# A change to a kernel

A Trainium2 kernel in Tile for eight cores. Each change is traced through the code before it is run; then its result is given, and at the end why.

## The inputs

From the reference program:

~~~python
D_MODEL = 1024
BATCH = 1
SEQ = 1024
DEPTH = 1
N_META = 16
HEAD_DIM = 64
CONV_WIDTH = D_MODEL // 4
CONV_HEADS = CONV_WIDTH // HEAD_DIM
CONV_K = 3
POOL_WIDTH = D_MODEL // 4
POOL_WINDOWS = (2, 4, 8, 16)
N_POOL_GROUPS = len(POOL_WINDOWS)
PG = POOL_WIDTH // N_POOL_GROUPS
ATTN_WIDTH = D_MODEL // 2
ATTN_HEADS = ATTN_WIDTH // HEAD_DIM
MIX_WIDTH = CONV_WIDTH + POOL_WIDTH + ATTN_WIDTH
IN_WIDTH = 3 * CONV_WIDTH + POOL_WIDTH + 3 * ATTN_WIDTH
D_FF = 4 * D_MODEL
Q_BLOCK = 128
EPS = 1e-6
SPLITS = (CONV_WIDTH, 2 * CONV_WIDTH, 3 * CONV_WIDTH,
          3 * CONV_WIDTH + POOL_WIDTH,
          3 * CONV_WIDTH + POOL_WIDTH + ATTN_WIDTH,
          3 * CONV_WIDTH + POOL_WIDTH + 2 * ATTN_WIDTH)
kernel_name = "hybrid_conv_pool_stickbreak_trunk"
_drawn_inputs = setup_float32
def setup_float32(seed: int = 0) -> dict:
    key = jax.random.key(0)
    ks = jax.random.split(key, 12)
    f32 = jnp.float32
    nrm = lambda k, s: jax.random.normal(k, s, f32)
    return {
        "x": nrm(ks[0], (BATCH, SEQ, D_MODEL)),
        "meta_tokens": nrm(ks[1], (N_META, D_MODEL)),
        "g_mix": 1.0 + 0.02 * nrm(ks[2], (DEPTH, D_MODEL)),
        "w_in": nrm(ks[3], (DEPTH, D_MODEL, IN_WIDTH)) * D_MODEL ** -0.5,
        "w_conv": nrm(ks[4], (DEPTH, CONV_K, CONV_WIDTH)) * CONV_K ** -0.5,
        "w_pool": nrm(ks[5], (DEPTH, N_POOL_GROUPS, PG, PG)) * PG ** -0.5,
        "pool_scale": 1.0 + 0.02 * nrm(ks[6], (DEPTH, POOL_WIDTH)),
        "w_out": nrm(ks[7], (DEPTH, MIX_WIDTH, D_MODEL)) * MIX_WIDTH ** -0.5,
        "g_mlp": 1.0 + 0.02 * nrm(ks[8], (DEPTH, D_MODEL)),
        "w_up": nrm(ks[9], (DEPTH, D_MODEL, D_FF)) * D_MODEL ** -0.5,
        "w_down": nrm(ks[10], (DEPTH, D_FF, D_MODEL)) * D_FF ** -0.5,
        "g_final": 1.0 + 0.02 * nrm(ks[11], (D_MODEL,)),
    }
def setup_float32(seed=0):
    import zlib
    import numpy as np
    out = dict(_drawn_inputs(seed))
    spreads = {}
    factors = {'meta_tokens': 2.744,
     'g_mix': 2.988,
     'pool_scale': 31.506,
     'g_mlp': 13.403,
     'g_final': 7.973}
    for name, (base, spread) in spreads.items():
        noise = np.random.default_rng([zlib.crc32(name.encode()), seed]).standard_normal(out[name].shape)
        drawn = base * np.exp(spread * noise) if base else spread * noise
        out[name] = __import__('jax').numpy.asarray(drawn.astype(out[name].dtype))
    for name, factor in factors.items():
        out[name] = (out[name] * factor).astype(out[name].dtype)
    return out
def setup_inputs():
    return {k: jnp.asarray(v).astype(jnp.bfloat16) for k, v in setup_float32(0).items()}
~~~

## The kernel

This version passes the check below.

~~~python
from contextlib import ExitStack
import numpy as np
import concourse.bass as bass
from concourse import mybir
from concourse.libnrt import PhysicalAddress, logical_to_physical_core_id
from concourse.masks import make_identity
from concourse.replica_groups import get_dma_mask_from_physical
F32 = mybir.dt.float32
BF = mybir.dt.bfloat16
AF = mybir.ActivationFunctionType
ALU = mybir.AluOpType
ET = mybir.EngineType
EPS = 1e-6
GROUP = [list(range(8))]
def input_shard_spec():
    return {
        "w_up": (None, None, "hbm"),
        "w_down": (None, None, "hbm"),
        "w_out": (None, None, "hbm"),
        "g_mlp": (None, "hbm"),
        "pool_scale": (None, "hbm"),
        "w_conv": (None, None, "hbm"),
        "w_pool": (None, "hbm", None, None),
        "g_final": ("hbm",),
    }
def target(arm, rank):
    logical = arm.logical - arm.logical % 8 + rank
    phys = logical_to_physical_core_id(logical, arm.node_id_4)
    mask = get_dma_mask_from_physical(arm.pa.phys, phys)
    return PhysicalAddress.from_phys(phys, node_id=arm.node_id_4), mask
def pieces_of(m):
    n = -(-(16 + 128 * m) // 512)
    base, extra = divmod(m, n)
    sizes = [base + (1 if j >= n - extra else 0) for j in range(n)]
    cuts, at = [], 0
    for s in sizes:
        cuts.append((at, at + s))
        at += s
    return cuts
def kernel(tc, ins, outs):
    nc = tc.nc
    x, meta, w_in = ins["x"], ins["meta_tokens"], ins["w_in"]
    w_up, w_down, w_out = ins["w_up"], ins["w_down"], ins["w_out"]
    out = outs[0]
    V, S, G, T, Y = nc.vector, nc.scalar, nc.gpsimd, nc.tensor, nc.sync
    pid = Y.partition_id()
    par = Y.snap(pid % 2)
    opar = Y.snap(1 - par)
    pair = Y.snap(pid // 2)
    pid_v = V.partition_id()
    xcol = V.snap((pid_v % 2) * 512)
    pid_g = G.partition_id()
    win_g = G.snap((pid_g // 2) * 1024)
    pid_s = S.partition_id()
    win_s = S.snap((pid_s // 2) * 1024)
    coef = np.zeros((2, 128, 4), np.float32)
    for p in range(2):
        for half in range(2):
            w = (2, 4, 8, 16)[2 * p + half]
            coef[p, 64 * half : 64 * half + 64] = (w >= 4, w >= 8, w >= 16, 1.0 / w)
    coef_d = nc.inline_tensor(coef.reshape(256, 4))
    es = ExitStack()
    sb = es.enter_context(tc.sbuf_pool(name="sb", bufs=1))
    ring2 = es.enter_context(tc.sbuf_pool(name="ring2", bufs=2))
    ring3 = es.enter_context(tc.sbuf_pool(name="ring3", bufs=3))
    xpool = es.enter_context(tc.sbuf_pool(name="xp", bufs=5))
    xT = sb.tile([128, 9, 8, 128], BF, name="xT")
    yr = [sb.tile([128, 8, 64], BF, name=f"yr{t}") for t in range(2)]
    ycp_o = sb.tile([128, 2, 2, 128], BF, name="ycp_o")
    hT_o = [sb.tile([128, 4, 128], BF, name=f"hT_o{t}") for t in range(2)]
    hs_o = sb.tile([128, 2], F32, name="hs_o")
    mT_o = [[sb.tile([128, 8, 128], BF, name=f"mT_o{t}{i}") for i in range(2)] for t in range(2)]
    og = [
        sb.tile([128, 8, n + 1], mybir.dt.int32, name=f"og{i}") for i, n in enumerate((256, 128, 80, 48))
    ]
    with es, tc.collective(
        replica_groups=GROUP,
        shared_outs=[
            xT[:, 5:9], yr[0][:], yr[1][:], ycp_o[:], hT_o[0][:], hT_o[1][:], hs_o[:],
            *[m[:] for mt in mT_o for m in mt], *[o[:] for o in og],
        ],
        sems=15,
    ) as cc, tc.manual_schedule():
        S_X, S_A2A, S_YCP, S_H, S_HS, S_M, S_G = 0, 1, 3, 4, 6, 7, 11
        def pair_send(dst, src, sem):
            for arm in tc.SwitchCoreId([ET.Pool]):
                pa, mask = target(arm, (arm.logical % 8) ^ 1)
                cc.remote_dma(
                    dst, src, remote_sem=cc.sems[sem], pid=pa.pnc, routing_id=pa.rid, dma_engine_mask=mask
                )
                cc.wait_inc(cc.sems[sem], bin(mask).count("1"), acquire=[dst])
        recent = []
        def load(dst, src, paced=True):
            i = Y.dma_start(out=dst, in_=src)
            if paced and len(recent) >= 3:
                tc.add_manual_dep(
                    i.ins, recent[-3].ins.name,
                    mybir.DependencyInfo(mybir.DependencyClass.Sync, mybir.DependencyReason.DATA),
                    reason="pace",
                )
            recent.append(i)
            return i
        warm = sb.tile([1, 1], F32, name="warm")
        V.memset(warm[:], 0.0)
        xts = []
        def load_x(i):
            t_ = xpool.tile([128, 1024], BF, name="xt")
            load(t_[:], x[0, 128 * i : 128 * i + 128, :], False)
            xts.append(t_)
        load_x(0)
        S.activation(warm[:], warm[:], AF.Sigmoid)
        pg = sb.tile([8, 128], BF, name="pg")
        xm = sb.tile([16, 1024], BF, name="xm")
        S.dma_start(out=pg[:], in_=ins["g_mix"][0].rearrange("(a b) -> a b", b=128))
        S.dma_start(out=xm[:], in_=meta[:, :])
        ident = sb.tile([128, 128], BF, name="ident")
        make_identity(nc, ident[:])
        wblk = sb.tile([128, 128], BF, name="wblk")
        V.memset(wblk[:], 0.0)
        xo = sb.tile([128, 2, 512], BF, name="xo")
        xq = x[0].rearrange("(t q p) d -> q p t d", t=2, p=128)
        own = xpool.tile([128, 1024], BF, name="xt")
        load(own[:], xq[bass.ds(pair, 1), :, 1, :].rearrange("o p d -> (o p) d"), False)
        load_x(1)
        w_ina = w_in[0].rearrange("(a p) n -> p a n", p=128)
        wqkv = sb.tile([128, 8, 192], BF, name="wqkv")
        def load_w(c):
            load(wqkv[:, :, 64 * c : 64 * c + 64], w_ina[:, :, bass.ds(pid * 64 + (1024 + 512 * c), 64)], False)
        load_w(1)
        load_x(2)
        load_w(0)
        load_x(3)
        load_w(2)
        prow = sb.tile([8, 128], BF, name="prow")
        cf = sb.tile([128, 4], F32, name="cf")
        load(prow[5:8, :], ins["w_conv"][0], False)
        load(prow[4:5, :], ins["pool_scale"][:, :], False)
        load(cf[:], coef_d[:][bass.ds(par * 128, 128), :], False)
        for g in range(2):
            load(wblk[64 * g : 64 * g + 64, 64 * g : 64 * g + 64], ins["w_pool"][0, g], False)
        load(prow[0:4, :], ins["g_mlp"][0].rearrange("(a b) -> a b", b=128), False)
        wcp = [ring2.tile([128, 4, 512], BF, name="wcp") for _ in range(2)]
        for c in (2, 1, 0, 3):
            for h in range(2):
                load(
                    wcp[h][:, :, 128 * c : 128 * c + 128],
                    w_ina[:, 4 * h : 4 * h + 4, bass.ds(par * 128 + 256 * c, 128)],
                )
        load(xo[:], xq[bass.ds(pair, 1), :, :, bass.ds(par * 512, 512)].rearrange("o p t d -> (o p) t d"))
        wo = sb.tile([128, 8, 512], BF, name="wo")
        wor = w_out[0]
        for k, row in enumerate((par * 128, par * 128 + 256, opar * 128, opar * 128 + 256)):
            load(wo[:, k, :], wor[bass.ds(row, 128), :])
        for h in range(2):
            load(
                wo[:, 4 + 2 * h : 6 + 2 * h, :],
                wor[512 + 256 * h : 768 + 256 * h, :].rearrange("(a p) n -> p a n", p=128),
            )
        gf = sb.tile([128, 512], BF, name="gf")
        load(gf[:], ins["g_final"][0:512].partition_broadcast(128))
        wu = [sb.tile([128, 8, 512], BF, name=f"wu{i}") for i in range(4)]
        w_upa = w_up[0].rearrange("(a p) n -> p a n", p=128)
        for i in range(4):
            for half, p_ in ((0, par), (1, opar)):
                for q in range(2):
                    load(
                        wu[i][:, 4 * half + 2 * q : 4 * half + 2 * q + 2, :],
                        w_upa[:, bass.ds(p_ * 4 + 2 * q, 2), 512 * i : 512 * i + 512],
                    )
        w_dna = w_down[0].rearrange("(a p) n -> p a n", p=128)
        wd = []
        def load_wd(i, tile_):
            p_ = par if i < 4 else opar
            for q in range(2):
                load(
                    tile_[:, 1024 * q : 1024 * q + 1024].rearrange("p (a n) -> p a n", a=2),
                    w_dna[:, bass.ds(p_ * 16 + (4 * (i % 4) + 2 * q), 2), :],
                )
            wd.append(tile_)
        for i in range(4):
            load_wd(i, sb.tile([128, 2048], BF, name=f"wd{i}"))
        mask = sb.tile([128, 512], BF, name="mask")
        G.memset(mask[:], 0.0)
        G.affine_select(
            out=mask[:, 384:512], in_=mask[:, 384:512], pattern=[[-1, 128]], compare_op=ALU.is_gt, fill=1.0, base=0,
            channel_multiplier=1,
        )
        eps = sb.tile([128, 1], F32, name="eps")
        G.memset(eps[:], EPS)
        mhalf = sb.tile([128, 8], F32, name="mhalf")
        G.memset(mhalf[:], -0.5)
        VV = sb.tile([128, 9, 64], BF, name="VV")
        G.memset(VV[:, 0, :], 0.0)
        NB = 3
        aa = [sb.tile([128, 9 * 128], BF, name=f"aa{i}") for i in range(NB)]
        for a_ in aa:
            G.memset(a_[:, 16:128], 0.0)
        mm = es.enter_context(tc.psum_pool(name="mm", bufs=3))
        pt = es.enter_context(tc.psum_pool(name="pt", bufs=2))
        pz = es.enter_context(tc.psum_pool(name="pz", bufs=2))
        pv = es.enter_context(tc.psum_pool(name="pv", bufs=1))
        ss = sb.tile([128, 6], F32, name="ss")
        rs = sb.tile([128, 6], F32, name="rs")
        srcs = [xm, *xts, own]
        junks = []
        def stat(i):
            n = 16 if i == 0 else 128
            junk = sb.tile([128, 1024], BF, name="junk") if not junks else junks[0]
            junks.append(junk)
            S.activation(junk[0:n, :], srcs[i][0:n, :], AF.Square, accum_out=ss[0:n, i : i + 1])
        def rstd(i):
            n = 16 if i == 0 else 128
            G.tensor_scalar(rs[0:n, i : i + 1], ss[0:n, i : i + 1], 1.0 / 1024, EPS, ALU.mult, ALU.add)
            G.tensor_tensor(rs[0:n, i : i + 1], rs[0:n, i : i + 1], mhalf[0:n, 0:1], ALU.pow)
        xgs = sb.tile([128, 4, 128], BF, name="xgs")
        gm = sb.tile([128, 8], F32, name="gm")
        pc = sb.tile([128, 8], F32, name="pc")
        def params(dst, src):
            pc_p = pt.tile([128, 8], BF, name="tp")
            T.transpose(pc_p[:], src[:], ident[0:8, 0:8])
            V.tensor_copy(dst[:], pc_p[:])
        xns = {}
        tps = {}
        def scaled(i):
            n = 16 if i == 0 else 128
            xn = ring2.tile([128, 1024], BF, name="xn")
            if i == 5:
                V.tensor_scalar(xn[:, 0:512], own[:, bass.ds(xcol, 512)], rs[:, 5:6], None, ALU.mult)
            else:
                V.tensor_scalar(xn[0:n, :], srcs[i][0:n, :], rs[0:n, i : i + 1], None, ALU.mult)
            xns[i] = xn
        def transposed(i):
            n = 16 if i == 0 else 128
            tp = pt.tile([128, 8, 128], BF, name="tp")
            for k in range(4 if i == 5 else 8):
                T.transpose(tp[:, k, 0:n], xns[i][0:n, 128 * k : 128 * k + 128], ident[0:n, 0:n])
            tps[i] = tp
        def gained(i):
            n = 16 if i == 0 else 128
            if i == 5:
                V.tensor_copy(xgs[:], tps[i][:, 0:4, :])
            elif i in (2, 3):
                S.copy(xT[:, i, :, :], tps[i][:])
            else:
                V.tensor_copy(xT[:, i, :, 128 - n : 128], tps[i][:, :, 0:n])
        def scale_w(c0, c1):
            w_ = wqkv[:, :, c0:c1]
            V.tensor_tensor(w_, w_, gm[:].unsqueeze(2).broadcast_to([128, 8, c1 - c0]), ALU.mult)
        def scale_xw():
            for k in range(8):
                V.tensor_scalar(xw[:, k, 1], xw[:, k, 1], gm[:, k : k + 1], None, ALU.mult)
        def send_x():
            inc = cc.remote_dma_broadcast_einops(
                xT[:, 5:9].rearrange("p j (h k) t -> p (j h) (k t)", h=2), xgs[:].rearrange("p k t -> p (k t)"),
                remote_sem=cc.sems[S_X], repeat="R p f -> S p R f",
            )
            cc.wait_inc(cc.sems[S_X], inc, acquire=[xT[:, 5:9]])
        QT = sb.tile([64, 1024], BF, name="QT")
        KT = sb.tile([64, 1040], BF, name="KT")
        def project_meta():
            kp = mm.tile([128, 512], F32, name="mm")
            for k in range(8):
                T.matmul(
                    kp[0:64, 0:16], lhsT=wqkv[:, k, 64:128], rhs=xT[:, 0, k, 112:128],
                    start=(k == 0), stop=(k == 7),
                )
            for k in range(8):
                T.matmul(
                    kp[0:16, 64:128], lhsT=xT[:, 0, k, 112:128], rhs=wqkv[:, k, 128:192],
                    start=(k == 0), stop=(k == 7),
                )
            S.copy(KT[:, 0:16], kp[0:64, 0:16])
            S.copy(VV[0:16, 0, :], kp[0:16, 64:128])
        def project_qk(t0, nt):
            n = 128 * nt
            qk = mm.tile([128, 512], F32, name="mm")
            for k in range(8):
                T.matmul(
                    qk[:, 0:n].rearrange("p (t n) -> p t n", t=nt), lhsT=wqkv[:, k, 0:128],
                    rhs=xT[:, 1 + t0 : 1 + t0 + nt, k, :], start=(k == 0), stop=(k == 7),
                )
            S.copy(QT[:, 128 * t0 : 128 * t0 + n], qk[0:64, 0:n])
            V.tensor_copy(KT[:, 16 + 128 * t0 : 16 + 128 * t0 + n], qk[64:128, 0:n])
        def project_v(t0, nt):
            vp = mm.tile([128, 512], F32, name="mm")
            for t in range(nt):
                for k in range(8):
                    T.matmul(
                        vp[:, 64 * t : 64 * t + 64], lhsT=xT[:, 1 + t0 + t, k, :], rhs=wqkv[:, k, 128:192],
                        start=(k == 0), stop=(k == 7),
                    )
            S.copy(VV[:, 1 + t0 : 1 + t0 + nt, :].rearrange("p a b -> p (a b)"), vp[:, 0 : 64 * nt])
        ysrc = [sb.tile([128, 8, 64], BF, name=f"ysrc{t}") for t in range(2)]
        blocks = {}
        pieces = []
        for i in range(8):
            for b0, b1 in reversed(pieces_of(i + 1)):
                pieces.append((i, b0, b1))
        def stage_a(s):
            i, b0, b1 = pieces[s]
            diag = b1 == i + 1
            k0 = 0 if b0 == 0 else 16 + 128 * b0
            k1 = 16 + 128 * b1
            n = k1 - k0
            if diag:
                P_ = ring2.tile([128, 1041], F32, name="P")
                blocks[i] = P_
                V.memset(P_[:, k1 : k1 + 1], 1.0)
            P_ = blocks[i]
            a_ = aa[i % NB]
            z = pz.tile([128, 512], F32, name="z")
            T.matmul(z[:, 0:n], lhsT=QT[:, 128 * i : 128 * i + 128], rhs=KT[:, k0:k1], start=True, stop=True)
            p_ = ring2.tile([128, 512], F32, name="p")
            S.activation(p_[:, 0:n], z[:, 0:n], AF.Sigmoid, scale=-0.125)
            V.tensor_tensor_scan(
                P_[:, k0:k1][:, ::-1], p_[:, 0:n][:, ::-1], (mask[:, 512 - n : 512] if diag else p_[:, 0:n])[:, ::-1],
                1.0 if diag else P_[:, k1 : k1 + 1], ALU.mult, ALU.max if diag else ALU.bypass,
            )
            if b0 == 0:
                G.tensor_tensor(a_[:, 0:16], P_[:, 1:17], P_[:, 0:16], ALU.subtract)
            kk = 16 + 128 * b0
            G.tensor_tensor(
                a_[:, 128 + 128 * b0 : 128 + 128 * b1], P_[:, kk + 1 : k1 + 1], P_[:, kk:k1], ALU.subtract
            )
        aTs = {}
        yvs = {}
        def stage_b(s):
            i, b0, b1 = pieces[s]
            lo = 0 if b0 == 0 else b0 + 1
            nb = b1 + 1 - lo
            tp = pt.tile([128, 8, 128], BF, name="tp")
            for b in range(nb):
                T.transpose(tp[:, b, :], aa[i % NB][:, 128 * (lo + b) : 128 * (lo + b) + 128], ident[:])
            aT = ring3.tile([128, 5, 128], BF, name="aT")
            if s > 10:
                V.tensor_copy(aT[:, 0:nb, :], tp[:, 0:nb, :])
            else:
                S.copy(aT[:, 0:nb, :], tp[:, 0:nb, :])
            aTs[s] = aT
        def stage_c(s):
            i, b0, b1 = pieces[s]
            lo = 0 if b0 == 0 else b0 + 1
            nb = b1 + 1 - lo
            diag = b1 == i + 1
            if diag:
                yvs[i] = pv.tile([128, 64], F32, name="av")
            for b in reversed(range(nb)):
                T.matmul(
                    yvs[i][:], lhsT=aTs[s][:, b, :], rhs=VV[:, lo + b, :], start=(diag and b == nb - 1),
                    stop=(lo + b == 0),
                )
            if lo == 0:
                s0 = 2 * (i % 4)
                S.copy(ysrc[i // 4][:, s0 : s0 + 2, :], yvs[i][:].unsqueeze(1).broadcast_to([128, 2, 64]))
        def send_y(t):
            inc = cc.remote_dma_broadcast_einops(
                yr[t][:], ysrc[t][:], remote_sem=cc.sems[S_A2A + t], rearrange="R p S f -> S p R f"
            )
            cc.wait_inc(cc.sems[S_A2A + t], inc, acquire=[yr[t][:]])
        dg = sb.tile([128, 3, 128], BF, name="dg")
        ycp = sb.tile([128, 2, 2, 128], BF, name="ycp")
        cx = sb.tile([128, 2, 130], F32, name="cx")
        cs = sb.tile([128, 2, 130], BF, name="cs")
        cb = sb.tile([128, 2, 128], F32, name="cb")
        pin = sb.tile([128, 2, 144], F32, name="pin")
        xf = xT[:].rearrange("p j k t -> p (j k t)")
        def conv_weights():
            for j in range(3):
                G.tensor_scalar(dg[:, j, :], ident[:], pc[:, 5 + j : 6 + j], 1.0, ALU.mult, ALU.mult)
        xw = sb.tile([128, 8, 2, 144], BF, name="xw")
        def window(t):
            for first, n, at in ((0, 16, 112), (1, 128, 0)):
                base = 1024 * (4 * t + first)
                if t == 0:
                    src = xf[:, bass.ds(win_g + base, 1024)].rearrange("p (k n) -> p k n", k=8)[:, :, at : at + n]
                    gb = gm[:].unsqueeze(2).broadcast_to([128, 8, n])
                    G.tensor_tensor(xw[:, :, t, 16 * first : 16 * first + n], src, gb, ALU.mult)
                else:
                    src = xf[:, bass.ds(win_s + base, 1024)].rearrange("p (k n) -> p k n", k=8)[:, :, at : at + n]
                    S.copy(xw[:, :, t, 16 * first : 16 * first + n], src)
        def cproj(c, halo):
            n = 128 + halo
            ps_ = mm.tile([128, 512], F32, name="mm")
            pst = ps_[:, 0 : 2 * n].rearrange("p (t n) -> p t n", t=2)
            for k in range(8):
                T.matmul(
                    pst, lhsT=wcp[k // 4][:, k % 4, 128 * c : 128 * c + 128], rhs=xw[:, k, :, 16 - halo : 144],
                    start=(k == 0), stop=(k == 7),
                )
            return pst
        def conv_a():
            S.copy(cx[:], cproj(2, 2))
        def conv_b():
            V.tensor_mul(cs[:], cproj(1, 2), cx[:])
        def conv_c():
            S.copy(cb[:], cproj(0, 0))
        def conv_d():
            S.copy(pin[:], cproj(3, 16))
        wsum = [sb.tile([128, 2, 144], F32, name=f"wsum{w}") for w in (2, 4, 8, 16)]
        pooled = sb.tile([128, 2, 128], BF, name="pooled")
        def window_sums(steps):
            for i in steps:
                src, w = wsum[i - 1], 1 << i
                if i == 0:
                    V.tensor_tensor(wsum[0][:, :, 1:144], pin[:, :, 1:144], pin[:, :, 0:143], ALU.add)
                elif i < 4:
                    V.scalar_tensor_tensor(
                        wsum[i][:, :, 2 * w - 1 : 144], src[:, :, w - 1 : 144 - w], cf[:, i - 1 : i],
                        src[:, :, 2 * w - 1 : 144], ALU.mult, ALU.add,
                    )
                else:
                    V.scalar_tensor_tensor(
                        pooled[:], src[:, :, 16:144], cf[:, 3:4], pin[:, :, 16:144], ALU.mult, ALU.subtract
                    )
        def conv_e():
            cvp = mm.tile([128, 512], F32, name="mm")
            cv = cvp[:, 0:256].rearrange("p (t n) -> p t n", t=2)
            for j in range(3):
                T.matmul(cv, lhsT=dg[:, j, :], rhs=cs[:, :, j : j + 128], start=(j == 0), stop=(j == 2))
            V.tensor_mul(ycp[:, 0, :, :], cv, cb[:])
        def conv_f():
            plp = mm.tile([128, 512], F32, name="mm")
            pl = plp[:, 0:256].rearrange("p (t n) -> p t n", t=2)
            T.matmul(pl, lhsT=wblk[:], rhs=pooled[:], start=True, stop=True)
            V.tensor_scalar(ycp[:, 1, :, :], pl, pc[:, 4:5], None, ALU.mult)
        h32 = sb.tile([128, 2, 512], F32, name="h32")
        hs = sb.tile([128, 2], F32, name="hs")
        hTm = [sb.tile([128, 4, 128], BF, name=f"hTm{t}") for t in range(2)]
        hps = {}
        def h_cp(t, ks):
            if t not in hps:
                hps[t] = mm.tile([128, 512], F32, name="mm")
            for k in ks:
                src = ycp if k < 2 else ycp_o
                T.matmul(hps[t][:], lhsT=src[:, k % 2, t, :], rhs=wo[:, k, :], start=(k == 0), stop=(t == 0 and k == 3))
        yTs = {}
        def y_transpose(t):
            tp = pt.tile([128, 8, 128], BF, name="tp")
            for c in range(4):
                T.transpose(tp[:, c, :], yr[t][:, 2 * c : 2 * c + 2, :].rearrange("p a b -> p (a b)"), ident[:])
            yT = ring2.tile([128, 512], BF, name="hb")
            (S.copy if t == 0 else V.tensor_copy)(yT[:], tp[:, 0:4, :].rearrange("p a b -> p (a b)"))
            yTs[t] = yT
        hbs = {}
        def h_attn(t):
            for c in range(4):
                T.matmul(
                    hps[t][:], lhsT=yTs[t][:, 128 * c : 128 * c + 128], rhs=wo[:, 4 + c, :], start=False,
                    stop=(t == 1 and c == 3),
                )
        def h_out(t):
            hp = hps[t]
            hb = ring2.tile([128, 512], BF, name="hb")
            V.tensor_add(hb[:], hp[:], xo[:, t, :])
            V.tensor_add(h32[:, t, :], hp[:], xo[:, t, :])
            hbs[t] = hb
        def h_transpose(t):
            if t == 0:
                tp = pz.tile([128, 512], F32, name="z")[:].bitcast(BF).rearrange("p (k n) -> p k n", k=8)
            else:
                tp = pt.tile([128, 8, 128], BF, name="tp")
            for k in range(4):
                T.transpose(tp[:, k, :], hbs[t][:, 128 * k : 128 * k + 128], ident[:])
            for k in range(4):
                V.tensor_scalar(hTm[t][:, k, :], tp[:, k, :], pc[:, k : k + 1], None, ALU.mult)
            pair_send(hT_o[t][:], hTm[t][:], S_H + t)
        def h_stat(t):
            junk = ring2.tile([128, 512], BF, name="hb")
            S.activation(junk[:], h32[:, t, :], AF.Square, accum_out=hs[:, t : t + 1])
        mT = [[sb.tile([128, 8, 128], BF, name=f"mT{t}{i}") for i in range(2)] for t in range(2)]
        ups = {}
        def mlp_up(t, g, half, js=(0, 1)):
            if (t, g) not in ups:
                pool, name = (pz, "z") if g else (mm, "mm")
                ups[t, g] = [pool.tile([128, 512], F32, name=name) for _ in range(2)]
            for j in js:
                for kk in range(4 * half, 4 * half + 4):
                    src = hTm[t] if half == 0 else hT_o[t]
                    for f in range(4):
                        T.matmul(
                            ups[t, g][j][:, 128 * f : 128 * f + 128],
                            lhsT=wu[2 * g + j][:, kk, 128 * f : 128 * f + 128], rhs=src[:, kk % 4, :],
                            start=(kk == 0 and f == 0), stop=(kk == 7), skip_group_check=True,
                        )
        def up_out(t, g):
            for j in range(2):
                rl = ring2.tile([128, 512], F32, name="p")
                S.activation(rl[:], ups[t, g][j][:], AF.Relu)
                V.tensor_mul(
                    mT[t][g][:, 4 * j : 4 * j + 4, :].rearrange("p a b -> p (a b)"), rl[:], rl[:]
                )
            pair_send(mT_o[t][g][:], mT[t][g][:], S_M + 2 * t + g)
        r2 = sb.tile([128, 2], F32, name="r2")
        dps = {}
        def mlp_down(i, ks, t, c0, n):
            if i not in dps:
                dps[i] = mm.tile([128, 512], F32, name="mm")
            for k in ks:
                src = mT[t][k // 8] if k < 16 else mT_o[t][(k - 16) // 8]
                at = 512 * (k % 4) + c0
                T.matmul(
                    dps[i][:, 0:n], lhsT=src[:, k % 8, :], rhs=wd[k // 4][:, at : at + n],
                    start=(k == 0), stop=(k == 31),
                )
        def send_out(i, t, c0, n):
            h2 = ring2.tile([128, 512], F32, name="p")
            V.scalar_tensor_tensor(
                h2[:, 0:n], dps[i][:, 0:n], r2[:, t : t + 1], h32[:, t, c0 : c0 + n], ALU.mult, ALU.add
            )
            og_s = sb.tile([128, n // 2 + 1], mybir.dt.int32, name=f"og_s{i}")
            junk = ring2.tile([128, 512], BF, name="hb")
            m = n // 2
            S.activation(junk[:, 0:n], h2[:, 0:n], AF.Square, accum_out=og_s[:, m : m + 1].bitcast(F32))
            V.tensor_mul(og_s[:, 0:m].bitcast(BF), h2[:, 0:n], gf[:, c0 : c0 + n])
            inc = cc.remote_dma_broadcast_einops(
                og[i][:], og_s[:, 0 : m + 1], remote_sem=cc.sems[S_G + i], repeat="R p f -> S p R f"
            )
            cc.wait_inc(cc.sems[S_G + i], inc, acquire=[og[i][:]])
        def finish(t, parts):
            st = sb.tile([128, 4], F32, name=f"st{t}")
            sp = sb.tile([128, 4, 2, len(parts)], F32, name=f"sp{t}")
            for j, (i, c0, n) in enumerate(parts):
                V.tensor_copy(
                    sp[:, :, :, j], og[i][:, :, n // 2].rearrange("p (a b) -> p a b", b=2).bitcast(F32)
                )
            V.tensor_reduce(st[:], sp[:].rearrange("p a b c -> p a (b c)"), mybir.AxisListType.X, ALU.add)
            S.activation(st[:], st[:], AF.Sqrt, bias=eps[:], scale=1.0 / 1024)
            V.reciprocal(st[:], st[:])
            for q in range(4):
                fin = xpool.tile([128, 1024], BF, name="xt")
                for i, c0, n in parts:
                    src = og[i][:, 2 * q : 2 * q + 2, 0 : n // 2].bitcast(BF)
                    dst = fin[:].rearrange("p (a b) -> p a b", a=2)[:, :, c0 : c0 + n]
                    if q == 3 or q == 0 and i == 2:
                        S.activation(dst, src, AF.Copy, scale=st[:, q : q + 1])
                    else:
                        V.tensor_scalar(dst, src, st[:, q : q + 1], None, ALU.mult)
                Y.dma_start(out=out[0, 512 * t + 128 * q : 512 * t + 128 * q + 128, :], in_=fin[:])
        scratch = pv.tile([128, 64], F32, name="av")
        def keep_warm(n):
            for _ in range(n):
                T.matmul(scratch[:], lhsT=ident[:], rhs=ident[:, 0:64], start=True, stop=True)
        for i in (1, 5, 0, 2, 3, 4):
            stat(i)
        for i in (1, 5, 0, 2):
            rstd(i)
        params(gm, pg)
        keep_warm(42)
        scaled(1)
        transposed(1)
        keep_warm(9)
        scaled(5)
        gained(1)
        scaled(0)
        transposed(5)
        keep_warm(13)
        gained(5)
        send_x()
        rstd(3)
        rstd(4)
        scale_w(0, 128)
        transposed(0)
        keep_warm(18)
        scaled(2)
        gained(0)
        project_qk(0, 1)
        transposed(2)
        keep_warm(7)
        gained(2)
        scaled(3)
        transposed(3)
        gained(3)
        scaled(4)
        scale_w(128, 192)
        transposed(4)
        project_qk(1, 1)
        gained(4)
        window(0)
        project_meta()
        project_v(0, 2)
        project_qk(2, 2)
        stage_a(0)
        stage_a(1)
        window(1)
        project_v(2, 2)
        stage_a(2)
        project_qk(4, 4)
        params(pc, prow)
        for s in range(14):
            if s == 6:
                send_y(0)
            if s + 3 < 14:
                stage_a(s + 3)
            if s == 0:
                scale_xw()
                conv_weights()
            if s == 1:
                project_v(4, 4)
            if s == 2:
                conv_d()
            if s == 3:
                window_sums((0, 1))
                conv_a()
            if s == 4:
                window_sums((2, 3))
                conv_b()
            if s == 5:
                window_sums((4,))
                conv_c()
            if s == 6:
                conv_e()
                conv_f()
            if s == 7:
                pair_send(ycp_o[:], ycp[:], S_YCP)
            if s == 8:
                h_cp(0, range(2))
            if s == 9:
                h_cp(1, range(2))
                h_attn(0)
                h_cp(0, range(2, 4))
                h_out(0)
            if s == 10:
                h_cp(1, range(2, 4))
                for i in (4, 5):
                    load_wd(i, ring2.tile([128, 1041], F32, name="P")[:].bitcast(BF))
                for i in (6, 7):
                    load_wd(i, ring2.tile([128, 4, 512], BF, name="wcp")[:].rearrange("p a n -> p (a n)"))
            stage_b(s)
            if s > 11:
                mlp_up(0, 0, 0, (s - 12,))
            if s:
                stage_c(s - 1)
            if s == 8:
                y_transpose(0)
            if s == 10:
                h_transpose(0)
        stage_c(13)
        send_y(1)
        h_stat(0)
        S.activation(warm[:], warm[:], AF.Sqrt)
        mlp_up(0, 0, 1)
        y_transpose(1)
        up_out(0, 0)
        mlp_up(0, 1, 0)
        h_attn(1)
        h_out(1)
        mlp_up(0, 1, 1, (0,))
        h_transpose(1)
        mlp_up(0, 1, 1, (1,))
        h_stat(1)
        up_out(0, 1)
        pair_send(hs_o[:], hs[:], S_HS)
        mlp_down(0, range(32), 0, 0, 512)
        V.tensor_add(r2[:], hs[:], hs_o[:])
        V.tensor_scalar(r2[:], r2[:], 1.0 / 1024, EPS, ALU.mult, ALU.add)
        V.reciprocal(r2[:], r2[:])
        mlp_up(1, 0, 0)
        send_out(0, 0, 0, 512)
        mlp_up(1, 0, 1)
        up_out(1, 0)
        mlp_up(1, 1, 0)
        mlp_up(1, 1, 1)
        finish(0, [(0, 0, 512)])
        up_out(1, 1)
        last = [(1, 0, 256), (2, 256, 160), (3, 416, 96)]
        (_, c1, n1), (_, c2, n2), (_, c3, n3) = last
        mlp_down(1, range(24), 1, c1, n1)
        mlp_down(2, range(24), 1, c2, n2)
        mlp_down(1, range(24, 32), 1, c1, n1)
        send_out(1, 1, c1, n1)
        mlp_down(2, range(24, 32), 1, c2, n2)
        send_out(2, 1, c2, n2)
        mlp_down(3, range(32), 1, c3, n3)
        send_out(3, 1, c3, n3)
        finish(1, last)
~~~

## The check

Each version is built for the chip and then run in the instruction-level simulator with its race detector on. The run must end, and the outputs must be finite and agree with the reference within bounds. A version can fail by a data race, a semaphore race, a deadlock, NaN or inf, wrong values, a read of memory that it has not written, or a refusal by the build. The simulator fills memory that was never written with NaN and refuses most reads of bytes that still belong to an earlier tile. Tile gives a tile its slot at its first write; tiles of one tag take their slots in the order in which the code first writes them, while other ready work may be reordered; a deadlock over slots is found when the kernel is built.

## Change 1, to the kernel above

~~~diff
--- before.py
+++ after.py
@@ -255,8 +255,8 @@
                 remote_sem=cc.sems[S_X], repeat="R p f -> S p R f",
             )
             cc.wait_inc(cc.sems[S_X], inc, acquire=[xT[:, 5:9]])
-        QT = sb.tile([64, 1024], BF, name="QT")
-        KT = sb.tile([64, 1040], BF, name="KT")
+        QT = sb.tile([128, 1024], BF, name="QT")
+        KT = sb.tile([128, 1040], BF, name="KT")
         def project_meta():
             kp = mm.tile([128, 512], F32, name="mm")
             for k in range(8):
@@ -269,7 +269,7 @@
                     kp[0:16, 64:128], lhsT=xT[:, 0, k, 112:128], rhs=wqkv[:, k, 128:192],
                     start=(k == 0), stop=(k == 7),
                 )
-            S.copy(KT[:, 0:16], kp[0:64, 0:16])
+            S.copy(KT[0:64, 0:16], kp[0:64, 0:16])
             S.copy(VV[0:16, 0, :], kp[0:16, 64:128])
         def project_qk(t0, nt):
             n = 128 * nt
@@ -279,8 +279,10 @@
                     qk[:, 0:n].rearrange("p (t n) -> p t n", t=nt), lhsT=wqkv[:, k, 0:128],
                     rhs=xT[:, 1 + t0 : 1 + t0 + nt, k, :], start=(k == 0), stop=(k == 7),
                 )
-            S.copy(QT[:, 128 * t0 : 128 * t0 + n], qk[0:64, 0:n])
-            V.tensor_copy(KT[:, 16 + 128 * t0 : 16 + 128 * t0 + n], qk[64:128, 0:n])
+            S.copy(QT[0:64, 128 * t0 : 128 * t0 + n], qk[0:64, 0:n])
+            if t0 == 4:
+                S.copy(QT[64:128, 512:1024], qk[0:64, 0:n])
+            V.tensor_copy(KT[0:64, 16 + 128 * t0 : 16 + 128 * t0 + n], qk[64:128, 0:n])
         def project_v(t0, nt):
             vp = mm.tile([128, 512], F32, name="mm")
             for t in range(nt):
@@ -296,8 +298,23 @@
         for i in range(8):
             for b0, b1 in reversed(pieces_of(i + 1)):
                 pieces.append((i, b0, b1))
+        zs = {}
+        beside = {5: 6, 7: 8, 9: 10, 12: 13}
+        def scores(s, row=0):
+            i, b0, b1 = pieces[s]
+            k0 = 0 if b0 == 0 else 16 + 128 * b0
+            k1 = 16 + 128 * b1
+            zs[s] = pz.tile([128, 512], F32, name="z")
+            T.matmul(
+                zs[s][:, 0 : k1 - k0], lhsT=QT[row : row + 64, 128 * i : 128 * i + 128],
+                rhs=KT[row : row + 64, k0:k1], start=True, stop=True,
+            )
         def stage_a(s):
             i, b0, b1 = pieces[s]
+            if s not in zs:
+                scores(s)
+                if s in beside:
+                    scores(beside[s], 64)
             diag = b1 == i + 1
             k0 = 0 if b0 == 0 else 16 + 128 * b0
             k1 = 16 + 128 * b1
@@ -308,8 +325,7 @@
                 V.memset(P_[:, k1 : k1 + 1], 1.0)
             P_ = blocks[i]
             a_ = aa[i % NB]
-            z = pz.tile([128, 512], F32, name="z")
-            T.matmul(z[:, 0:n], lhsT=QT[:, 128 * i : 128 * i + 128], rhs=KT[:, k0:k1], start=True, stop=True)
+            z = zs[s]
             p_ = ring2.tile([128, 512], F32, name="p")
             S.activation(p_[:, 0:n], z[:, 0:n], AF.Sigmoid, scale=-0.125)
             V.tensor_tensor_scan(
@@ -581,6 +597,7 @@
         project_qk(2, 2)
         stage_a(0)
         stage_a(1)
+        G.tensor_copy(KT[64:128, 0:400], KT[0:64, 0:400])
         window(1)
         project_v(2, 2)
         stage_a(2)
@@ -589,6 +606,8 @@
         for s in range(14):
             if s == 6:
                 send_y(0)
+            if s == 7:
+                conv_f()
             if s + 3 < 14:
                 stage_a(s + 3)
             if s == 0:
@@ -609,7 +628,6 @@
                 conv_c()
             if s == 6:
                 conv_e()
-                conv_f()
             if s == 7:
                 pair_send(ycp_o[:], ycp[:], S_YCP)
             if s == 8:
~~~

### Trace

1. The hunks in order.
- `QT` and `KT` become 128 partitions high. Their bytes per partition stay at 2048 and 2080.
- `project_meta` now writes `KT[0:64, 0:16]`.
- `project_qk` writes `[0:64]`, and for `t0 == 4` an added ScalarE copy fills `QT[64:128, 512:1024]`.
- New `zs`, `beside` and `scores` allocate tag "z" in `pz` (2 slots, one bank each). The matmul takes partitions `row : row + 64`.
- `stage_a` calls `scores` when its tile is missing, and issues a second one for the paired piece.
- `z = zs[s]` replaces the old allocation and matmul.
- A Pool copy moves `KT[0:64, 0:400]` to `KT[64:128, 0:400]`.
- `conv_f()` moves from the end of `s == 6` to the start of `s == 7`.

2. Pieces. `pieces_of(m)` gives one piece for m = 1..3; (0,2),(2,4) for 4; (0,2),(2,5) for 5; (0,3),(3,6) for 6; (0,3),(3,7) for 7; (0,2),(2,5),(5,8) for 8. Reversed per block, the numbering is: 0 (0,0,1), 1 (1,0,2), 2 (2,0,3), 3 (3,2,4), 4 (3,0,2), 5 (4,2,5), 6 (4,0,2), 7 (5,3,6), 8 (5,0,3), 9 (6,3,7), 10 (6,0,3), 11 (7,5,8), 12 (7,2,5), 13 (7,0,2). The pairs 5:6, 7:8, 9:10 and 12:13 therefore each join two pieces of one block. The second always has `b0 == 0`, hence `k0 = 0`.

3. Does a row-64 matmul read bytes that were never written? Pieces 6 and 13 read columns 0..272 of the upper `KT`, and 8 and 10 read 0..400. The Pool copy fills exactly 0:400. On the `QT` side, blocks 4, 5, 6 and 7 read columns 512..1024, which `S.copy(QT[64:128, 512:1024], qk[0:64, 0:n])` fills with n = 512. Every byte read in the upper half has a writer.

4. Is the source of the Pool copy complete where it is issued? Columns 0:16 come from `project_meta`, 16:144 from `project_qk(0, 1)`, 144:272 from `project_qk(1, 1)` and 272:528 from `project_qk(2, 2)`. All four are traced before `stage_a(0)`, and the copy follows `stage_a(1)`. Tile sees these as read-after-write and adds the waits. `project_qk(4, 4)` later writes lower columns 528..1040, disjoint from both sides of the copy. The first upper reader is `scores(6, 64)`, issued in `stage_a(5)` at s = 2, after both the copy and `project_qk(4, 4)` in the code. Order and contents hold.

5. Is that Pool copy legal? It is bf16, SBUF to SBUF, 64 partitions from start 0 to start 64, with no PSUM operand. The Trainium skill's GPSIMD page speaks of each core owning sixteen partitions in ordinary compute. It does not say whether a plain copy may have input and output starting at different partitions. Starts 0 and 64 with a count of 64 are quadrant-aligned. No printed line shows a refusal, so some uncertainty stays here. On the Pool queue, its neighbours are the `stage_a(1)` subtraction before it and the `stage_a(2)` subtraction after it. Neither touches `KT`, so the warning about Q7 cores starting the next instruction early has no shared bytes to act on.

6. The added ScalarE copy reads `qk` in PSUM, partitions 0..63, as fp32 and writes SBUF bf16 at start 64. ScalarE may read PSUM, and the existing VectorE line reads `qk[64:128]` out of the same bank. ScalarE and VectorE in one quadrant of one bank is a collision danger, but these two read different quadrants; besides, both access one tile, and Tile serializes same-bank accesses of two engines within a tensor. The slot is released only after all three readers. That closes it.

7. Is the row-64 matmul well formed? `lhsT` is [64, 128] and `rhs` [64, n], both starting at partition 64; the output starts at partition 0 of its own bank, with n = 272 or 400, at most 512 fp32. The skill's TensorE page has the row position follow the operands' start partition, and 64 is allowed. Both operands come from the same `row`, so they agree. The contraction covers 64 head dimensions with identical copies of Q and K, so the value equals that of the old matmul.

8. Two row tiles may run at once, and the PSUM page warns that different row tiles must not write one bank together. Do 5 and 6 share a bank? `zs[5]` and `zs[6]` are two live tiles of a 2-slot pool, so two banks. Slot reuse: the bank of `zs[6]` last held `zs[4]`, from row 0. The new write waits for the release of `zs[4]`, meaning its Sigmoid has read it, which itself waited on that matmul. The same chain separates 6 from 8, 8 from 10, and 11 from 13. No two row tiles meet in a bank without a ScalarE read between them.

9. Deadlock over "z" slots? First writes are in order 0,1,2,3,4,5,6,7,...,13. With two slots, it is enough here that the reader of tile k−2 is traced before tile k.
- `stage_a(5)`: z5 needs the Sigmoid of 3, z6 the Sigmoid of 4; both stages are earlier.
- `stage_a(6)` makes no tile and reads z6.
- `stage_a(7)`: z7 needs 5, z8 needs 6; done.
- `stage_a(9)`: needs 7 and 8. `stage_a(11)`: z11 needs 9.
- `stage_a(12)`: z12 needs 10, z13 needs the Sigmoid of 11, traced in `stage_a(11)`.
- `h_transpose(0)` at s = 10 needs z12, traced at s = 9; z13's Sigmoid comes at the top of s = 10, before the two `mlp_up` tiles.

No TensorE instruction waits on a reader placed behind it in a way that needs that instruction.

10. Is anything else consumed in a different order within `stage_a`? `n`, `k0`, `k1` and `diag` are still computed there. "p" and "P" keep their places. The scan for piece 6 still uses `blocks[4]` with `P_[:, k1 : k1 + 1]` from piece 5, traced earlier. Only the scores came forward; the recurrence did not.

11. `conv_f` move. It reads `pooled` from `window_sums((4,))` at s = 5, and writes `ycp[:, 1]`. Its "mm" tile still follows that of `conv_e`, and the next "mm" tile is `h_cp` at s = 8. `pair_send(ycp_o[:], ycp[:], S_YCP)` stands lower in the s = 7 body, after the new call, so the send carries both halves. The mm order is the same as before.

12. Semaphores: no index, count or `wait_inc` changed, and no wait was dropped with the removed lines. Space: two tiles grow only in partitions, and the page on Bass states that the allocator reserves the bytes on all 128 anyway, so SBUF use stays level.

13. Weighing. No fault came out of the trace. The riskiest new access is the read of `KT[64:128, k0:k1]` by `scores(beside[s], 64)`, closed by `G.tensor_copy(KT[64:128, 0:400], KT[0:64, 0:400])`, whose 400 columns equal the largest need. The leftover doubt is a build refusal of the partition-shifting Pool copy or of the row tile. The forecast is a pass.

Verdict before the run: it passes the check (chance of passing: 86 in 100).

### Result

The version passed the check.

## Why change 1 passed

A near version read memory that it had not written, or went out of bounds:

~~~text
concourse.bass_interp.WorkerFailure: Worker process crashed during simulation: 1 (exit code 1), 2 (exit code 1), 3 (exit code 1), 4 (exit code 1), 5 (exit code 1), 6 (exit code 1), 7 (exit code 1), 8 (exit code 1)
Worker 1 raised RuntimeError: Attempt to read data for sbuf tensor ycp_263 (id: 64) accessed memory that's partially uninitialized
(The other workers' errors are in this exception's `raised`, and on stderr.)
~~~

From that version to this one:

~~~diff
--- before.py
+++ after.py
@@ -629,4 +629,5 @@
             if s == 6:
                 conv_e()
+            if s == 7:
                 pair_send(ycp_o[:], ycp[:], S_YCP)
             if s == 8:
~~~

The place most easily broken is the send of the conv and pool halves. `conv_e` writes `ycp[:, 0, :, :]` and `conv_f` writes `ycp[:, 1, :, :]`, while `pair_send(ycp_o[:], ycp[:], S_YCP)` reads all of `ycp`.

Change 1 moves `conv_f()` from trip 6 to the top of trip 7. The send must therefore stay below that call, and the line `if s == 7:` over the send keeps it there.

The near version lacks that one line, so the send sits under `if s == 6:`, right after `conv_e()` and a trip before `conv_f`. Its message says `ycp_263` is "partially uninitialized". The message names no range, but the code does: `conv_f` is the only writer of `ycp[:, 1]`, and it is called a trip later. Tile orders a read after writers already traced; a writer traced later can only be made to wait for the read.

The other new reads also hold. The upper half of `KT` has columns 0:400 written by the Pool copy, and the paired pieces need 272 or 400. `QT[64:128, 512:1024]` covers blocks 4 to 7. Paired scores take separate `z` tiles, and a reused bank is written only after the Sigmoid has read its last tile, so two row tiles never write one bank together, which the skill's PSUM page forbids. The cause of the near version's failure is read from its message and the code order.

The trace in hindsight. Step 11 decided the case: it noted that the send "stands lower in the s = 7 body", after the moved `conv_f()`, so both halves of `ycp` are written first. That is exactly what the near version loses. Step 13 named `KT[64:128, k0:k1]` as the riskiest access instead; that risk is real and was closed by the 400-column count in step 3 and the order in step 4. The doubt left in step 5, whether a Pool copy from start 0 to start 64 is accepted, and the doubt over the row-64 matmul are settled for the build and simulator by the pass. No chip run is shown.

To carry over. When a producer of part of a tile is moved to a later loop trip, check that each whole-tile reader, a remote send included, is still traced after it: in a later trip, or below it in the same trip.
